# Attention-to-expert transition rework: earlier recurrent-half output products, relocated router buffers, a new weight-slot order, and filler matmuls around routing

A Trainium2 kernel in Tile, reviewed for correctness before it was run.

## The reference

~~~python
import jax, jax.numpy as jnp
from jax import lax
import numpy as np
D_MODEL = 1024
BATCH = 1
SEQ = 512
DEPTH = 1
CHUNK = 64
D_MIX = D_MODEL
D_RNN = D_MIX // 2
RNN_BLOCKS = 8
RNN_BLOCK = D_RNN // RNN_BLOCKS
CONV_WIDTH = 4
RG_C = 8.0
N_HEADS = 8
HEAD_DIM = 64
D_ATTN = N_HEADS * HEAD_DIM
IDX_HEADS = 8
IDX_DIM = 64
TOPK_KEYS_MAX = 256
Q_BLOCK = 128
N_EXPERTS = 32
TOPK_EXPERTS = 4
D_FF = D_MODEL
SWIGLU_ALPHA = 1.702
SWIGLU_LIMIT = 7.0
MOE_BLOCK = 256
EPS = 1e-6
IN_SPLITS = [D_RNN, D_RNN, D_ATTN, D_ATTN, D_ATTN, IDX_HEADS * IDX_DIM, IDX_DIM, IDX_HEADS]
D_IN = sum(IN_SPLITS)
kernel_name = "hybrid_rglru_dsa_moe_adaln"
def rms_norm(x, g):
    xf = x.astype(jnp.float32)
    y = xf * lax.rsqrt(jnp.mean(xf * xf, axis=-1, keepdims=True) + EPS)
    return (y * g.astype(jnp.float32)).astype(x.dtype)
def rg_lru_branch(xr, xg, conv_w, conv_b, w_a, b_a, w_x, b_x, lam):
    B, S, _ = xr.shape
    xc = lax.conv_general_dilated(
        xr, conv_w[:, None, :].astype(xr.dtype), window_strides=(1,),
        padding=[(CONV_WIDTH - 1, 0)], dimension_numbers=("NWC", "WIO", "NWC"),
        feature_group_count=D_RNN) + conv_b
    xb = xc.reshape(B, S, RNN_BLOCKS, RNN_BLOCK)
    r = jax.nn.sigmoid((jnp.einsum("bshi,hij->bshj", xb, w_a).reshape(B, S, D_RNN) + b_a).astype(jnp.float32))
    i = jax.nn.sigmoid((jnp.einsum("bshi,hij->bshj", xb, w_x).reshape(B, S, D_RNN) + b_x).astype(jnp.float32))
    log_a = -RG_C * r * jax.nn.softplus(-lam.astype(jnp.float32))
    a = jnp.exp(log_a)
    mult = jnp.sqrt(-jnp.expm1(2.0 * log_a))
    u = mult * i * xc.astype(jnp.float32)
    def combine(left, right):
        a1, b1 = left
        a2, b2 = right
        return a1 * a2, a2 * b1 + b2
    _, h = lax.associative_scan(combine, (a, u), axis=1)
    return (jax.nn.gelu(xg.astype(jnp.float32)) * h).astype(xr.dtype)
def dsa_attention(q, k, v, q_idx, k_idx, w_idx):
    B, S = q.shape[0], q.shape[1]
    n_sel = min(TOPK_KEYS_MAX, S // 4)
    n_qb = S // Q_BLOCK
    key_chunk = jnp.arange(S) // CHUNK
    k_idx_f = k_idx.astype(jnp.float32)
    gather = jax.vmap(lambda t, idx: t[idx])
    def to_blocks(t):
        return jnp.swapaxes(t.reshape((B, n_qb, Q_BLOCK) + t.shape[2:]), 0, 1)
    def one_block(args):
        qb, qib, wb, bi = args
        q_chunk = (bi * Q_BLOCK + jnp.arange(Q_BLOCK)) // CHUNK
        s = jnp.einsum("bqhd,bsd->bqhs", qib.astype(jnp.float32), k_idx_f) * (IDX_DIM ** -0.5)
        score = jnp.einsum("bqh,bqhs->bqs", wb.astype(jnp.float32) * (IDX_HEADS ** -0.5), jax.nn.relu(s))
        admissible = key_chunk[None, :] <= q_chunk[:, None]
        score = jnp.where(admissible[None], score, -jnp.inf)
        _, sel = lax.top_k(score, n_sel)
        valid = (sel // CHUNK) <= q_chunk[None, :, None]
        ks = gather(k, sel)
        vs = gather(v, sel)
        logits = jnp.einsum("bqhd,bqkhd->bqhk", qb, ks).astype(jnp.float32) * (HEAD_DIM ** -0.5)
        logits = jnp.where(valid[:, :, None, :], logits, -jnp.inf)
        p = jax.nn.softmax(logits, axis=-1).astype(v.dtype)
        return jnp.einsum("bqhk,bqkhd->bqhd", p, vs)
    out = lax.map(one_block, (to_blocks(q), to_blocks(q_idx), to_blocks(w_idx), jnp.arange(n_qb)))
    return jnp.swapaxes(out, 0, 1).reshape(B, S, D_ATTN)
def moe_ffn(h, w_router, b_router, w1, b1, w2, b2):
    T, D = h.shape
    logits = (h @ w_router + b_router).astype(jnp.float32)
    top_val, top_e = lax.top_k(logits, TOPK_EXPERTS)
    gates = jax.nn.softmax(top_val, axis=-1).astype(h.dtype)
    TK = T * TOPK_EXPERTS
    e_flat = top_e.reshape(TK)
    tok_flat = jnp.arange(TK, dtype=jnp.int32) // TOPK_EXPERTS
    order = jnp.argsort(e_flat, stable=True)
    e_sorted = e_flat[order]
    counts = jnp.bincount(e_flat, length=N_EXPERTS)
    group_start = jnp.cumsum(counts) - counts
    padded = (counts + MOE_BLOCK - 1) // MOE_BLOCK * MOE_BLOCK
    pad_end = jnp.cumsum(padded)
    pad_start = pad_end - padded
    dest = pad_start[e_sorted] + jnp.arange(TK, dtype=jnp.int32) - group_start[e_sorted]
    n_rows = TK + N_EXPERTS * MOE_BLOCK
    n_blocks = n_rows // MOE_BLOCK
    row_tok = jnp.full((n_rows,), T, jnp.int32).at[dest].set(tok_flat[order])
    row_gate = jnp.zeros((n_rows,), h.dtype).at[dest].set(gates.reshape(TK)[order])
    block_e = jnp.minimum(jnp.searchsorted(pad_end, jnp.arange(n_blocks, dtype=jnp.int32) * MOE_BLOCK, side="right"), N_EXPERTS - 1)
    h_pad = jnp.concatenate([h, jnp.zeros((1, D), h.dtype)], axis=0)
    def expert_block(args):
        tok, gate, e = args
        u = h_pad[tok] @ w1[e] + b1[e]
        u_glu = jnp.minimum(u[:, ::2], SWIGLU_LIMIT)
        u_lin = jnp.clip(u[:, 1::2], -SWIGLU_LIMIT, SWIGLU_LIMIT)
        act = u_glu * jax.nn.sigmoid(SWIGLU_ALPHA * u_glu) * (u_lin + 1)
        return (act @ w2[e] + b2[e]) * gate[:, None]
    y = lax.map(expert_block, (row_tok.reshape(n_blocks, MOE_BLOCK), row_gate.reshape(n_blocks, MOE_BLOCK), block_e))
    return jax.ops.segment_sum(y.reshape(n_rows, D), row_tok, num_segments=T + 1)[:T]
def hybrid_layer(x, c, w_ada, b_ada, norm1_g, w_in, conv_w, conv_b, w_rg_a, b_rg_a, w_rg_x, b_rg_x,
                 lru_lambda, q_norm_g, k_norm_g, kidx_norm_g, rg_out_g, attn_out_g, w_out, norm2_g,
                 w_router, b_router, w1, b1, w2, b2):
    B, S, D = x.shape
    mod = jax.nn.silu(c) @ w_ada + b_ada
    sh1, sc1, g1, sh2, sc2, g2 = jnp.split(mod[:, None, :], 6, axis=-1)
    h = rms_norm(x, norm1_g) * (1 + sc1) + sh1
    z = h @ w_in
    xr, xg, q, k, v, qi, ki, wi = jnp.split(z, [int(s) for s in np.cumsum(IN_SPLITS)[:-1]], axis=-1)
    y_rnn = rg_lru_branch(xr, xg, conv_w, conv_b, w_rg_a, b_rg_a, w_rg_x, b_rg_x, lru_lambda)
    q = rms_norm(q.reshape(B, S, N_HEADS, HEAD_DIM), q_norm_g)
    k = rms_norm(k.reshape(B, S, N_HEADS, HEAD_DIM), k_norm_g)
    v = v.reshape(B, S, N_HEADS, HEAD_DIM)
    qi = qi.reshape(B, S, IDX_HEADS, IDX_DIM)
    ki = rms_norm(ki, kidx_norm_g)
    y_attn = dsa_attention(q, k, v, qi, ki, wi)
    mix = jnp.concatenate([rms_norm(y_rnn, rg_out_g), rms_norm(y_attn, attn_out_g)], axis=-1) @ w_out
    x = x + g1 * mix
    h2 = rms_norm(x, norm2_g) * (1 + sc2) + sh2
    ff = moe_ffn(h2.reshape(B * S, D), w_router, b_router, w1, b1, w2, b2).reshape(B, S, D)
    return x + g2 * ff
def setup_inputs(seed: int = 0) -> dict:
    key = jax.random.key(seed)
    ks = jax.random.split(key, 26)
    f32 = jnp.float32
    L = DEPTH
    def nrm(k, shape, scale):
        return jax.random.normal(k, shape, f32) * scale
    a_c = jax.random.uniform(ks[12], (L, D_RNN), f32, 0.81, 0.998)
    sig = a_c ** (1.0 / RG_C)
    return {
        "x": nrm(ks[0], (BATCH, SEQ, D_MODEL), 1.0),
        "c": nrm(ks[1], (BATCH, D_MODEL), 1.0),
        "w_ada": nrm(ks[2], (L, D_MODEL, 6 * D_MODEL), 0.5 * D_MODEL ** -0.5),
        "b_ada": nrm(ks[3], (L, 6 * D_MODEL), 0.02),
        "norm1_g": 1.0 + nrm(ks[4], (L, D_MODEL), 0.02),
        "w_in": nrm(ks[5], (L, D_MODEL, D_IN), D_MODEL ** -0.5),
        "conv_w": nrm(ks[6], (L, CONV_WIDTH, D_RNN), CONV_WIDTH ** -0.5),
        "conv_b": nrm(ks[7], (L, D_RNN), 0.02),
        "w_rg_a": nrm(ks[8], (L, RNN_BLOCKS, RNN_BLOCK, RNN_BLOCK), RNN_BLOCK ** -0.5),
        "b_rg_a": nrm(ks[9], (L, D_RNN), 0.02),
        "w_rg_x": nrm(ks[10], (L, RNN_BLOCKS, RNN_BLOCK, RNN_BLOCK), RNN_BLOCK ** -0.5),
        "b_rg_x": nrm(ks[11], (L, D_RNN), 0.02),
        "lru_lambda": jnp.log(sig) - jnp.log1p(-sig),
        "q_norm_g": 1.0 + nrm(ks[13], (L, HEAD_DIM), 0.02),
        "k_norm_g": 1.0 + nrm(ks[14], (L, HEAD_DIM), 0.02),
        "kidx_norm_g": 1.0 + nrm(ks[15], (L, IDX_DIM), 0.02),
        "rg_out_g": 1.0 + nrm(ks[16], (L, D_RNN), 0.02),
        "attn_out_g": 1.0 + nrm(ks[17], (L, D_ATTN), 0.02),
        "w_out": nrm(ks[18], (L, D_MIX, D_MODEL), D_MIX ** -0.5),
        "norm2_g": 1.0 + nrm(ks[19], (L, D_MODEL), 0.02),
        "w_router": nrm(ks[20], (L, D_MODEL, N_EXPERTS), D_MODEL ** -0.5),
        "b_router": nrm(ks[21], (L, N_EXPERTS), 0.01),
        "w1": nrm(ks[22], (L, N_EXPERTS, D_MODEL, 2 * D_FF), D_MODEL ** -0.5),
        "b1": nrm(ks[23], (L, N_EXPERTS, 2 * D_FF), 0.02),
        "w2": nrm(ks[24], (L, N_EXPERTS, D_FF, D_MODEL), D_FF ** -0.5),
        "b2": nrm(ks[25], (L, N_EXPERTS, D_MODEL), 0.02),
    }
def reference(x, c, w_ada, b_ada, norm1_g, w_in, conv_w, conv_b, w_rg_a, b_rg_a, w_rg_x, b_rg_x,
              lru_lambda, q_norm_g, k_norm_g, kidx_norm_g, rg_out_g, attn_out_g, w_out, norm2_g,
              w_router, b_router, w1, b1, w2, b2):
    for l in range(DEPTH):
        x = hybrid_layer(x, c, w_ada[l], b_ada[l], norm1_g[l], w_in[l], conv_w[l], conv_b[l],
                         w_rg_a[l], b_rg_a[l], w_rg_x[l], b_rg_x[l], lru_lambda[l], q_norm_g[l],
                         k_norm_g[l], kidx_norm_g[l], rg_out_g[l], attn_out_g[l], w_out[l], norm2_g[l],
                         w_router[l], b_router[l], w1[l], b1[l], w2[l], b2[l])
    return x
_drawn_inputs = setup_inputs
def setup_inputs(seed=0):
    import zlib
    import numpy as np
    out = dict(_drawn_inputs(seed))
    spreads = {}
    factors = {'norm1_g': 3.487,
     'conv_b': 3.69,
     'b_rg_a': 8.0,
     'b_rg_x': 8.0,
     'q_norm_g': 8.0,
     'k_norm_g': 8.0,
     'kidx_norm_g': 4.812,
     'rg_out_g': 8.0,
     'attn_out_g': 8.0,
     'norm2_g': 3.954,
     'b_router': 7.618,
     'b1': 8.0,
     'b2': 43.744}
    for name, (base, spread) in spreads.items():
        noise = np.random.default_rng([zlib.crc32(name.encode()), seed]).standard_normal(out[name].shape)
        drawn = base * np.exp(spread * noise) if base else spread * noise
        out[name] = __import__('jax').numpy.asarray(drawn.astype(out[name].dtype))
    for name, factor in factors.items():
        out[name] = (out[name] * factor).astype(out[name].dtype)
    return out
~~~

## The kernel before

This version passed the check below.

Parts that the change does not touch are left out, as marked.

~~~python
from contextlib import ExitStack
from functools import partial
import concourse.bass as bass
import concourse.tile as tile
from concourse import mybir
from concourse._compat import with_exitstack
F32 = mybir.dt.float32
F32R = mybir.dt.float32r
BF = mybir.dt.bfloat16
I32 = mybir.dt.int32
AF = mybir.ActivationFunctionType
OP = mybir.AluOpType
AX = mybir.AxisListType
PSUM = bass.MemoryType.PSUM
DRAM = bass.MemoryType.DRAM
S, D, H, HD, E, FF = 512, 1024, 8, 64, 32, 1024
NT = S // 128
KD = D // 128
EPS = 1e-6
NEG = -1.0e30
GONE = -3.0e38
LIMIT = 7.0
GLU_MAX = 6.9999532
CAP = 128
ARENA = 191
SLOT = 16
MAGIC = float(0x5F1FFFF9)
# ... lines 28 to 30 left out
def layer(ctx, tc, x, c, w_ada, b_ada, norm1_g, w_in, conv_w, conv_b, w_rg_a, b_rg_a, w_rg_x, b_rg_x,
# ... lines 32 to 34 left out
    V, A, T, G = nc.vector, nc.scalar, nc.tensor, nc.gpsimd
# ... lines 36 to 39 left out
    const = ctx.enter_context(tc.tile_pool(name="const", bufs=1))
    dram = ctx.enter_context(tc.tile_pool(name="dram", bufs=1, space=DRAM))
    psp = ctx.enter_context(tc.tile_pool(name="psp", bufs=1, space=PSUM))
    base = (nc.sbuf_usable_end - ARENA * 1024) // 1024 * 1024
    views = {}
    h2_d = dram.tile([S, D], F32, name="h2_d")
    mod_d = dram.tile([4, D], F32, name="mod_d")
    out_rows = out[0]
    bk = [psp.tile([128, 512], F32, name=f"bank{i}") for i in range(8)]
    turn = {}
    def bank(*which):
        n = turn[which] = turn.get(which, -1) + 1
        return bk[which[n % len(which)]]
    def mem(kb, *shape, dt=F32):
        n = 1
        for d in shape:
            n *= d
        key = (kb, n, dt)
        if key not in views:
            assert kb * 1024 % 32 == 0 and kb * 1024 + n * (2 if dt == BF else 4) <= nc.sbuf_usable_end - base
            views[key] = nc.alloc_sbuf_tensor_at(f"mem{len(views)}", [128, n], dt, offset=base + int(kb * 1024)).ap()
        v = views[key]
        if len(shape) > 1:
            names = "abcd"[:len(shape)]
            v = v.rearrange(f"p ({' '.join(names)}) -> p {' '.join(names)}", **dict(zip(names, shape)))
        return v
    def pair(kb, blocks, n, per, src):
        step = per * n / 256
        raw = [mem(kb + step * j, per, n) for j in range(blocks // per)]
        for j, t in enumerate(raw):
            src(t, slice(j * per, j * per + per))
        return raw, [mem(kb + step * j, per, n, dt=F32R) for j in range(blocks // per)]
    R = [SLOT * i for i in range(7)]
    hh, hl = mem(R[5], KD, S, dt=F32R), mem(R[6], KD, S, dt=F32R)
# ... lines 74 to 77 left out
    kiwi = mem(120, NT, HD + H)
    whi_at = (121.125, 131.375)
    wrt, cs32 = mem(139.375, KD, E), mem(140.375, KD, 32)
    xn = mem(141.625, NT, D)
    xr_gx = mem(141.625, 8, S + 3)
    xrp, gx = xr_gx[:, 0:4, :], xr_gx[:, 4:8, 0:S]
    kih, kil = mem(157.75, S, dt=F32R), mem(159.75, S, dt=F32R)
    kds = mem(161.75, S)
    rls = [mem(165.75 + 2 * j, S) for j in range(2)]
    masks = mem(169.75, 1280)
    mask = [masks[:, 64 * i * (i + 1):64 * (i + 1) * (i + 2)] for i in range(NT)]
    kh = mem(141.625, H, S, dt=F32R)
    kl = mem(161.75, 4, S, dt=F32R)
    qT = mem(174.75, H, S, dt=F32R)
    Ps = [mem(121.125 + 2 * j, S) for j in range(4)]
    PTs = [mem(129.125 + 2 * j, 4, 128) for j in range(4)]
    part = mem(R[6], NT, D)
    g1r = mem(157.75, D)
    A2r, sh2r = [mem(R[3] + 8 + 4 * j, D) for j in range(2)]
    sqB = mem(137.125, 512)
    jp = mem(187, 128, dt=I32)
    G.iota(jp, pattern=[[1, 128]], base=0, channel_multiplier=-1)
    ident = const.tile([128, 128], F32)
    V.tensor_scalar(ident, jp, 0.0, None, op0=OP.is_equal)
    later = const.tile([128, 128], BF)
    V.tensor_scalar(later, jp, 0.0, None, op0=OP.is_gt)
    onesb = const.tile([128, 128], BF)
    V.memset(onesb, 1.0)
    ones = const.tile([128, 32], F32)
    V.memset(ones, 1.0)
    slots = const.tile([128, 128], BF)
    G.iota(slots, pattern=[[1, 128]], base=0, channel_multiplier=0, allow_small_or_imprecise_dtypes=True)
    tok = const.tile([128, NT], F32)
    G.iota(tok, pattern=[[128, NT]], base=0, channel_multiplier=1, allow_small_or_imprecise_dtypes=True)
    fold = const.tile([128, E], F32)
    V.tensor_add(fold, ident[:, 0:32], ident[:, 32:64])
    V.tensor_add(fold, fold, ident[:, 64:96])
    V.tensor_add(fold, fold, ident[:, 96:128])
    def rstd_of(ss, n, name, t=None):
        if t is None:
            t = const.tile([128, 3, ss.shape[-1]], F32, name=name, tag=name, bufs=2)
# ... lines 119 to 137 left out
    cc = const.tile([128, KD], F32)
# ... lines 139 to 155 left out
    def load_vki(t, ks):
        nc.sync.dma_start(t[:, :, 0:256], wi_v[:, ks, 2304:2560])
        nc.sync.dma_start(t[:, :, 256:328], wi_v[:, ks, 3072:3144])
    def load_in(kb, c0, n=512):
        return pair(kb, KD, n, 2, lambda t, ks: nc.sync.dma_start(t, wi_v[:, ks, c0:c0 + n]))
    def part_of(t, a, b):
        return [v[:, :, a:b] for v in t[0]], [v[:, :, a:b] for v in t[1]]
    ss = const.tile([128, NT], F32)
# ... lines 164 to 171 left out
    svt = const.tile([128, 67], F32)
    p0 = bank(7)
    T.transpose(p0[:, :67], sv, ident[:67, :67])
    V.tensor_copy(svt, p0[:, :67])
    bcols = svt[:, 43:67].rearrange("p (v k) -> p v k", v=3)
    cs = const.tile([128, KD], F32)
# ... lines 178 to 182 left out
    for k in range(KD):
# ... lines 184 to 187 left out
        for i in range(NT):
            T.transpose(p[:, i * 128:(i + 1) * 128], xn[:, i, k * 128:(k + 1) * 128], ident)
        (A.copy if k % 2 else V.tensor_copy)(xT[k], p)
    ada1 = mem(184.75, 512)
    V.tensor_copy(ada1, pa)
    pt = bank(7).rearrange("p (j m) -> p j m", j=4)
    for j in range(4):
        T.transpose(pt[:, j, :], ada1[:, j * 128:(j + 1) * 128], ident)
    A1 = const.tile([128, KD], F32)
    B1 = const.tile([128, KD], F32)
# ... lines 198 to 201 left out
    for k in range(KD):
        h = mem(176.75 + 2 * (k % 4), S)
        (G if k % 2 else V).tensor_scalar(h, xT[k], A1[:, k:k + 1], B1[:, k:k + 1], op0=OP.mult, op1=OP.add)
        A.activation(hh[:, k, :], xT[k], AF.Identity, scale=A1[:, k:k + 1], bias=B1[:, k:k + 1])
        V.tensor_sub(hl[:, k, :], h, hh[:, k, :])
    V.tensor_scalar(svt[:, 20:28], svt[:, 20:28], 0.5, None, op0=OP.mult)
    cw = lambda j, b: svt[:, j * 4 + b:j * 4 + b + 1]
    cb = lambda b: svt[:, 16 + b:17 + b]
    bra = lambda b: svt[:, 20 + b:21 + b]
    brx = lambda b: svt[:, 24 + b:25 + b]
    grg = lambda b: svt[:, 32 + b:33 + b]
    gat = lambda b: svt[:, 36 + b:37 + b]
    gq, gk, gki = svt[:, 40:41], svt[:, 41:42], svt[:, 42:43]
    coef = const.tile([128, 4], F32)
    A.activation(coef, svt[:, 28:32], AF.Exp, scale=-1.0)
    A.activation(coef, coef, AF.Ln, bias=1.0)
    V.tensor_scalar(coef, coef, -4.0, None, op0=OP.mult)
    npiece = [0]
    def split_in(raw, low, sub=None):
        npiece[0] += 1
        hi = mem(whi_at[(npiece[0] + 1) % 2], KD, raw[0].shape[2], dt=F32R)
        for q in range(4):
            hilo(hi[:, 2 * q:2 * q + 2], low[q], raw[q], sub)
        return hi, lambda k: low[k // 2][:, k % 2]
    def tok_piece(t, evac, sub=None):
        n = t[0][0].shape[2]
        hi, lo = split_in(*t, sub)
        for i in range(NT):
# ... lines 230 to 274 left out
    ssk = const.tile([128, NT], F32)
# ... lines 276 to 285 left out
    wis = const.tile([128, NT, H], F32)
# ... lines 287 to 304 left out
    m8s = [[const.tile([128, 8], F32, name=f"m8{i}{j}") for j in range(2)] for i in range(1, NT)]
# ... lines 306 to 321 left out
    def rg_in(b):
# ... lines 323 to 331 left out
        V.scalar_tensor_tensor(u, pi, 1.0, u, op0=OP.add, op1=OP.mult)
        A.activation(a, m, AF.Exp, scale=coef[:, b:b + 1], bias=coef[:, b:b + 1])
        A.activation(m, m, AF.Tanh, scale=coef[:, b:b + 1], bias=coef[:, b:b + 1])
        A.activation(pr, a, AF.Square)
        V.scalar_tensor_tensor(m, pr, 1.0, m, op0=OP.add, op1=OP.mult)
# ... lines 337 to 345 left out
    def modulate(st):
# ... lines 347 to 353 left out
        for k in range(KD):
            nld[0] += 1
            t = mem(ats[st][nld[0] % len(ats[st])], 2, D)
            nc.sync.dma_start(t, wa_v[:, k].rearrange("p (v n) -> p v n", v=6)[:, va:vb + 1:vb - va])
            for g in range(4):
# ... lines 359 to 371 left out
    w_xg = load_in(R[2], 512)
    halves(ch_piece, w_xr, lambda a: (ev_xr, 2 * a), G)
    w_k = load_in(R[0], 1536)
    modulate(1)
    for b in range(4):
        rg_in(b)
    halves(ch_piece, w_xg, lambda a: (ev_xg, 2 * a), G)
    rg_out()
    w_v = load_in(R[1], 2048, 256)
# ... lines 381 to 383 left out
    def norm_heads(z, name, kb, tmp):
        sa = const.tile([128, NT * H], F32, name="sa" + name)
        for i in range(NT):
            sq = tmp[i % 2].rearrange("p (h d) -> p h d", h=H)
            A.activation(sq, z[:, i].rearrange("p (h d) -> p h d", h=H), AF.Square)
            V.reduce_sum(sa[:, i * H:(i + 1) * H], sq, axis=AX.X)
        return rstd_of(sa, HD, name, mem(kb, 3, NT * H)).rearrange("p (i h) -> p i h", i=NT)
    def prep_k(pr, r):
        k2 = mem(R[4] + 8 + 4 * (pr % 2), NT, 2, 2, HD)
# ... lines 393 to 396 left out
        for s in range(2):
            a = slice(64 * s, 64 * s + 64)
            p = bank(4, 5)
            for i in range(NT):
                T.transpose(p[:, i * 128:(i + 1) * 128], k2[:, i, s].rearrange("p a d -> p (a d)"), ident)
            A.activation(kh[:, 2 * pr + s, :], p, AF.Copy, scale=gk)
            V.scalar_tensor_tensor(kl[a, pr, :], p[a], gk[a], kh[a, 2 * pr + s, :], op0=OP.mult, op1=OP.subtract)
    def prep_q(pr):
        p = bank(4, 5)
        for i in range(NT):
            T.transpose(p[:, i * 128:(i + 1) * 128], zq[:, i, pr * 128:(pr + 1) * 128], ident)
        for s in range(2):
            a, b = slice(64 * s, 64 * s + 64), slice(64 - 64 * s, 128 - 64 * s)
# ... lines 410 to 412 left out
    def rows_of(t, v):
        nc.sync.dma_start(t, at(mod_d, v * D, [[0, 128], [1, D]]))
    def split_out(a, kb, g):
        raw, low = wo[a]
        hi = mem(kb, 4, D, dt=F32R)
        for b in range(4):
            G.tensor_mul(raw[b][:, 0], raw[b][:, 0], g1r)
# ... lines 420 to 422 left out
    ssA = const.tile([128, NT], F32)
    mh, ml = mem(R[3] + 8, 4, S, dt=F32R), mem(R[4], 4, S, dt=F32R)
    def rg_half():
        p = bank(7)
        sq = mem(R[4] + 8, 4, S)
        for b in range(4):
            A.activation(sq[:, b], yR[:, b], AF.Square)
            T.matmul(p[32 * b:32 * b + 32, :], ones, sq[:, b], start=True, stop=True)
        V.tensor_copy(sq[:, 0], p)
        p = bank(7)
        for i in range(NT):
            T.matmul(p[:, i:i + 1], sq[:, 0, i * 128:(i + 1) * 128], fold[:, 0:1], start=True, stop=True)
        V.tensor_copy(ssA, p[:, 0:NT])
        r = rstd_of(ssA, 512, "rs1")
# ... lines 437 to 439 left out
        return r, wh, wl
    def rg_out_half(i, n, r, wh, wl):
        p = bank(0, 1, 2, 3)
        ns = slice(n * 512, (n + 1) * 512)
# ... lines 444 to 446 left out
        V.scalar_tensor_tensor(part[:, i, ns], p, r[:, i:i + 1], part[:, i, ns], op0=OP.mult, op1=OP.add)
    halves(tok_piece, w_k, lambda a: (ev_tok(zk, 256 * a),), G)
    rk = norm_heads(zk, "k", 191, rls)
    tok_piece(w_v, ev_tok(zv, 0))
    for pr in range(4):
        prep_k(pr, rk)
    w_q = load_in(R[2], 1024)
    wo_v = w_out[0].rearrange("(b p) n -> p b n", p=128)
    wo = [None, None]
    def load_wo(a):
        wo[a] = pair(R[2 * a], 4, D, 1, lambda t, bs: nc.sync.dma_start(t, wo_v[:, 4 * a + bs.start:4 * a + bs.stop]))
    load_wo(0)
    rows_of(g1r, 0)
    brt = const.tile([128, E], F32)
    nc.sync.dma_start(brt, at(b_router, 0, [[0, 128], [1, E]]))
    nc.sync.dma_start(wrt, w_router[0].rearrange("(p k) e -> p k e", k=KD))
    half_a = rg_half()
    halves(tok_piece, w_q, lambda a: (ev_tok(zq, 256 * a),))
    for i in range(NT):
        nc.sync.dma_start(part[:, i], x[0, i * 128:(i + 1) * 128, :])
    load_wo(1)
    rq = norm_heads(zq, "q", 191.5, [mem(174.75 + 2 * j, S) for j in range(2)])
    for i in range(NT):
        z = zq[:, i].rearrange("p (h d) -> p h d", h=H)
        (G if i % 2 else V).tensor_mul(z, z, rq[:, i, :, None].to_broadcast([128, H, HD]))
    for pr in range(4):
        prep_q(pr)
    natt = [0]
    def attend(i, between):
        n = 128 * (i + 1)
        ts = slice(i * 128, (i + 1) * 128)
        po = bank(6, 7)
        sums = const.tile([128, 2, H], F32, name="sums", tag="sums", bufs=2)
        def values(h, PT):
            for j in range(i + 1):
                T.matmul(po[:, h * HD:(h + 1) * HD], PT[:, j, :], zv[:, j, h * HD:(h + 1) * HD],
                         start=(j == 0), stop=(j == i))
        for h in range(H):
            pr, s = h // 2, h % 2
            a = slice(64 * s, 64 * s + 64)
            p = bank(0, 1, 2, 3)
            T.matmul(p[:, :n], qT[:, h, ts], kh[:, h, :n], start=True, stop=False)
            T.matmul(p[:, :n], qT[a, h, ts], kl[a, pr, :n], start=False, stop=True)
            natt[0] += 1
            P, PT = Ps[natt[0] % 4], PTs[natt[0] % 4]
            low = const.tile([128, 1], F32, name="low", tag="low", bufs=4)
            V.tensor_tensor_reduce(P[:, :n], p[:, :n], mask[i], -float(HD ** -0.5), 3.0e38, OP.add, OP.min, low)
            A.activation(P[:, :n], P[:, :n], AF.Exp, scale=-1.0, bias=low, accum_out=sums[:, 0, h:h + 1])
            if s and between:
                between.pop(0)()
            pp = bank(4, 5)
            for j in range(i + 1):
                T.transpose(pp[:, j * 128:(j + 1) * 128], P[:, j * 128:(j + 1) * 128], ident)
            (A.copy if h % 2 else V.tensor_copy)(PT[:, 0:i + 1, :], pp[:, :n].rearrange("p (j q) -> p j q", j=i + 1))
            values(h, PT)
        V.reciprocal(sums[:, 1], sums[:, 0])
        V.tensor_mul(yB[:, i].rearrange("p (h d) -> p h d", h=H), po.rearrange("p (h d) -> p h d", h=H),
                     sums[:, 1, :, None].to_broadcast([128, H, HD]))
    selb = const.tile([128, NT, E], BF)
    gts = const.tile([128, NT, E], F32)
    c0 = const.tile([128, E], F32)
    def router_weights():
        cols = const.tile([128, 2, KD], F32, name="cols2")
# ... lines 510 to 515 left out
        V.tensor_mul(wrt, wrt, cols[:, 0, :, None].to_broadcast([128, KD, E]))
    def mix_in(i):
        y = yB[:, i]
        ssB = const.tile([128, 1], F32, name="ssB", tag="ssB", bufs=2)
        A.activation(sqB, y, AF.Square, accum_out=ssB)
        r = rstd_of(ssB, 512, "rB")
        bh, bl = [mem(R[3] + 2 * j, 4, 128, dt=F32R) for j in range(2)]
        p = bank(4, 5).rearrange("p (b t) -> p b t", b=4)
        for b in range(4):
            T.transpose(p[:, b], y[:, b * 128:(b + 1) * 128], ident)
        hilo(bh, bl, p)
        return bh, bl, r
    def mix_half(i, n, bh, bl, r, wh, wl):
        p = bank(0, 1, 2, 3)
        ns = slice(n * 512, (n + 1) * 512)
        for b in range(4):
            mm3(p, bh[:, b], bl[:, b], wh[:, b, ns], wl[b][:, ns], b, 4)
        V.scalar_tensor_tensor(part[:, i, ns], p, r, part[:, i, ns], op0=OP.mult, op1=OP.add)
    h2s = [mem(kb, D) for kb in (120, 128, R[0] + 12, R[0] + 8)]
    def router_tile(i):
        o = part[:, i]
        x2T, h2 = mem(R[0] + 4 * (i % 2), KD, 128), h2s[i]
        for q in range(2):
            p = bank(4, 5)
            for k in range(4):
                T.transpose(p[:, k * 128:(k + 1) * 128], o[:, 4 * q + k::KD], ident)
            A.copy(x2T[:, 4 * q:4 * q + 4, :], p.rearrange("p (k t) -> p k t", k=4))
        ss2 = const.tile([128, 1], F32, name="ss2", tag="ss2", bufs=2)
        A.activation(h2, o, AF.Square, accum_out=ss2)
        p = bank(0, 1, 2, 3)
        for k in range(KD):
            T.matmul(p[:, :E], x2T[:, k, :], wrt[:, k, :], start=(k == 0), stop=(k == KD - 1))
        r = rstd_of(ss2, D, "r2")
        lg = const.tile([128, E], F32, name="lgr", tag="lgr", bufs=2)
        V.scalar_tensor_tensor(lg, p[:, :E], r, c0, op0=OP.mult, op1=OP.add)
        if "logits" in dbg:
            nc.gpsimd.dma_start(dbg["logits"][i * 128:(i + 1) * 128, :], lg)
        m8 = const.tile([128, 12], F32, name="m8r", tag="m8r", bufs=2)
        V.max(m8[:, 0:8], lg)
        V.tensor_scalar(m8[:, 8:12], m8[:, 0:4], -1.0, None, op0=OP.mult)
        V.memset(m8[:, 4:8], 3.0e38)
        mr = const.tile([128, E], F32, name="mr", tag="mr", bufs=2)
        V.match_replace(mr, m8[:, 0:8], lg, GONE)
        V.tensor_scalar(selb[:, i, :], mr, 0.5 * GONE, None, op0=OP.is_lt)
        st = const.tile([128, 6], F32, name="str", tag="str", bufs=2)
        A.activation(st[:, 2:6], m8[:, 0:4], AF.Exp, bias=m8[:, 8:9], accum_out=st[:, 0:1])
        A.activation(lg, lg, AF.Exp, bias=m8[:, 8:9])
        for q in range(2):
            ns = slice(q * 512, (q + 1) * 512)
            V.scalar_tensor_tensor(h2[:, ns], o[:, ns], r, A2r[:, ns], op0=OP.mult, op1=OP.mult)
            (V if q else G).tensor_add(h2[:, ns], h2[:, ns], sh2r[:, ns])
        nc.gpsimd.dma_start(h2_d[i * 128:(i + 1) * 128, :], h2)
        V.reciprocal(st[:, 1:2], st[:, 0:1])
        V.scalar_tensor_tensor(gts[:, i, :], lg, st[:, 1:2], selb[:, i, :], op0=OP.mult, op1=OP.mult)
    for r in range(16):
        for i in (2, 3):
            select(i, r)
    upto_me = mem(191.5, 128, dt=BF)
    V.tensor_sub(upto_me, onesb, later)
    rg = [partial(rg_out_half, i, n, *half_a) for i in (3, 2, 1, 0) for n in range(2)]
    attend(3, rg[0:4])
    half_b = split_out(1, R[5], gat)
    b1t = const.tile([96, 2 * FF], BF)
    for n in range(2):
        ns = slice(n * FF, (n + 1) * FF)
        b1f = mem(R[3] + 4, FF)
        for j in range(3):
            nc.sync.dma_start(b1f[32 * j:32 * j + 32], b1[0, :, ns])
        b1o = b1f[0:96].rearrange("p (f two) -> p f two", two=2)[:, :, 1]
        G.tensor_scalar(b1o, b1o, 1.0, None, op0=OP.add)
        G.tensor_copy(b1t[:, ns], b1f[0:96])
        for j in range(1, 3):
            for q in range(j, 3):
                c = slice(32 * q, 32 * q + 32)
                G.tensor_sub(b1f[c], b1f[c], b1t[c, ns])
                G.tensor_copy(b1t[c, ns], b1f[c])
    m3 = mix_in(3)
    attend(2, rg[4:6] + [partial(mix_half, 3, n, *m3, *half_b) for n in range(2)])
    m2 = mix_in(2)
    attend(1, rg[6:8] + [partial(mix_half, 2, n, *m2, *half_b) for n in range(2)])
    router_weights()
    for t, v in ((A2r, 1), (sh2r, 2)):
        rows_of(t, v)
    router_tile(3)
    m1 = mix_in(1)
    attend(0, [partial(mix_half, 1, n, *m1, *half_b) for n in range(2)])
    router_tile(2)
    m0 = mix_in(0)
    for n in range(2):
        mix_half(0, n, *m0, *half_b)
    router_tile(1)
    router_tile(0)
    BT = 32
    BLOCKS = [3, 3] + [4] * 6 + [3] * 10 + [2] * 12 + [1] * 2
    ranks = {n: [r for r in range(2, E) if BLOCKS[r] == n] for n in (1, 2, 3, 4)}
    ORDER = [0, 1] + [ranks[n].pop(0) for n in [4, 2, 3, 2, 3] * 5 + [4, 2, 1, 2, 1]]
    NBS = [BLOCKS[r] for r in ORDER]
    xgs = [mem(144, D), mem(112, D), mem(116, D)]
    xTs = [mem(124 + 4 * j, KD, CAP) for j in range(2)]
    aT = mem(132, 4, 2, 128)
    biasb = [mem(136 + 2 * j, 512) for j in range(2)]
    act = mem(140, 4, 256)
    ys = mem(120, D)
    g2h = mem(187, 512)
    b2f = mem(183, D)
    ysum = mem(189, 512)
    gT = mem(189, 128)
    nslot = [0]
    slots_at = (164, 148, R[1], R[4], R[2], R[5], R[0], R[3], R[6])
    idx_all = const.tile([128, E], I32)
    gate_h = const.tile([128, 2, E], F32)
    spread = mem(180, 256).rearrange("p (r m b t) -> p r m b t", r=2, m=2, b=2)
    foldb = const.tile([128, 2], BF)
    rpos = const.tile([128, E], F32)
    tgs = [const.tile([128, 2, 8], F32, name=f"rtg{j}") for j in range(2)]
    sels = const.tile([128, NT, E], BF)
    gtss = const.tile([128, NT, E], F32)
    perm = const.tile([128, E], F32)
    permb = const.tile([128, E], BF)
    ids = const.tile([128, E], I32)
    cnt = const.tile([128, E], F32)
    pos = const.tile([128, NT, E], F32)
    pay = const.tile([128, NT, E, 5], BF)
    gone = const.tile([128, E], F32)
    for m in range(2):
        G.tensor_copy(spread[:, :, m], ident.rearrange("p (r b t) -> p r b t", r=2, b=2))
    G.tensor_copy(foldb, fold[:, 0:2])
    for t in tgs:
        G.memset(t, 0.0)
    for i in range(NT):
        G.memset(pay[:, i, :, 0], float(i))
        G.tensor_copy(pay[:, i, :, 1], tok[:, 0:1].to_broadcast([128, E]))
    for j in range(E):
        G.memset(rpos[:, j:j + 1], float(ORDER[j]))
# ... lines 650 to 654 left out
    def places(sel, gate, c0, c1):
        n = c1 - c0
        pp, pn = bank(2, 3), bank(2, 3)
        for i in range(NT):
            c = slice(i * E, i * E + n)
            for j in range(i):
                T.matmul(pp[:, c], onesb, sel[:, j, c0:c1], start=(j == 0), stop=False)
            T.matmul(pp[:, c], later, sel[:, i, c0:c1], start=(i == 0), stop=True)
            T.matmul(pn[:, c], upto_me, sel[:, i, c0:c1], start=True, stop=(i == NT - 1))
            for j in range(i + 1, NT):
                T.matmul(pn[:, c], onesb, sel[:, j, c0:c1], start=False, stop=(j == NT - 1))
        un, df, rem = [mem(132 + 0.5 * j, NT, E)[:, :, 0:n] for j in range(3)]
        V.tensor_add(un, pn[:, :NT * E].rearrange("p (i e) -> p i e", i=NT)[:, :, 0:n], tok[:, :, None].to_broadcast([128, NT, n]))
# ... lines 668 to 670 left out
        g = gate[:, :, c0:c1]
        V.tensor_copy(pay[:, :, c0:c1, 2], g)
        V.tensor_sub(rem, g, pay[:, :, c0:c1, 2])
        V.tensor_copy(pay[:, :, c0:c1, 3], rem)
        V.tensor_sub(rem, rem, pay[:, :, c0:c1, 3])
        V.tensor_copy(pay[:, :, c0:c1, 4], rem)
    def rank_experts():
        p = bank(2, 3)
        for i in range(NT):
            T.matmul(p[32 * i:32 * i + 32, 0:128], gts[:, i, :], ident, start=True, stop=True)
        A.copy(gT, p[:, 0:128])
        pc = bank(2, 3)
        for j in range(NT):
            T.matmul(pc[:, 0:E], onesb, selb[:, j, :], start=(j == 0), stop=(j == NT - 1))
        key = mem(133.5, 3, E)
        mine = mem(134, 8)
# ... lines 687 to 692 left out
        V.tensor_scalar(key[:, 2], key[:, 0], mine[:, 1:2], None, op0=OP.is_gt)
        V.reduce_sum(mine[:, 2:3], key[:, 2], axis=AX.X)
        V.tensor_scalar(perm, rpos, mine[:, 2:3], None, op0=OP.is_equal)
        G.tensor_copy(permb, perm)
        ps = [bank(2, 3, 6, 7) for i in range(NT)]
        for i in range(NT):
            T.matmul(ps[i][:, 0:E], gT[32 * i:32 * i + 32], perm[32 * i:32 * i + 32], start=True, stop=True)
            V.tensor_copy(gtss[:, i], ps[i][:, 0:E])
        p = bank(2, 3)
        T.matmul(p[:, 0:E], tok[0:E, 0:1].to_broadcast([E, 128]), perm[0:E], start=True, stop=True)
        V.tensor_copy(ids, p[:, 0:E])
        V.tensor_scalar(sels, gtss, 0.0, None, op0=OP.is_gt)
        pc = bank(2, 3)
        for j in range(NT):
            T.matmul(pc[:, :E], onesb, sels[:, j, :], start=(j == 0), stop=(j == NT - 1))
        V.tensor_copy(cnt, pc[:, :E])
    def wslot(blocks, n, src):
        nslot[0] += 1
        kb = slots_at[(nslot[0] - 1) % len(slots_at)]
        t = [mem(kb + 8 * j, blocks, n) for j in range(2)]
        for j in range(2):
            nc.sync.dma_start(t[j], src(j))
        return t
    nroute = [0]
    def route(e0, n, place=None, load=None):
        place = place or (lambda i, e: pos[:, i, e:e + 1])
        load = load or (lambda i, e: pay[:, i, e, :])
        p = bank(4, 5)
        for e in range(e0, e0 + n):
            oh = mem(181 + e % 2, NT, CAP, dt=BF)
            for i in range(NT):
                V.tensor_scalar(oh[:, i, :], slots, place(i, e), None, op0=OP.is_equal)
            for i in range(NT):
                T.matmul(p[:, (e - e0) * 8:(e - e0) * 8 + 5], oh[:, i, :], load(i, e),
                         start=(i == 0), stop=(i == NT - 1))
        v = const.tile([128, 8, 5], F32, name="rtv", tag="rtv", bufs=2)
        nroute[0] += 1
# ... lines 730 to 736 left out
        for r in range(2):
            T.matmul(p[:, 8 * r:8 * r + 8], spread[:, r].rearrange("p m b t -> p (m b t)"), tg[:, 1], start=True, stop=True)
        V.tensor_copy(gate_h[:, :, e0:e0 + n], p[:, 0:16].rearrange("p (r e) -> p r e", r=2)[:, :, 0:n])
    def gather(r, to, nb):
# ... lines 741 to 743 left out
    def turn_x(j, frm, nb):
        n = BT * (4 if nb == 3 else nb)
        for q in range(2):
            p = bank(4, 5).rearrange("p (k t) -> p k t", k=4)
            for k in range(4):
                T.transpose(p[:, k, 0:n], xgs[frm][0:n, 4 * q + k::KD], ident[0:n, 0:n])
            (V.tensor_copy if q else A.copy)(xTs[j % 2][:, 4 * q:4 * q + 4, 0:n], p[:, :, 0:n])
    def select_x(n):
        oh = mem(134.25, NT, n)
        for i in range(NT):
            V.tensor_scalar(oh[:, i], slots[:, 0:n], pos[:, i, 0:1], None, op0=OP.is_equal)
        for q in range(2):
            p = bank(4, 5).rearrange("p (k t) -> p k t", k=4)
            for k in range(4):
                for i in range(NT):
                    T.matmul(p[:, k, 0:n], h2s[i][:, 4 * q + k::KD], oh[:, i], start=(i == 0), stop=(i == NT - 1))
            (V.tensor_copy if q else A.copy)(xTs[0][:, 4 * q:4 * q + 4, 0:n], p[:, :, 0:n])
    def bias(j, col):
        p = bank(4, 5)
        for n in range(4):
            T.matmul(p[32 * n:32 * n + 32, :], col[0:96].to_broadcast([96, 32]), b1t[:, n * 512:(n + 1) * 512], start=True, stop=True)
        A.copy(biasb[j % 2], p)
    def load_up(src):
        return [t for q in range(4) for t in wslot(1, 2 * FF, lambda j: src[:, 2 * q + j:2 * q + j + 1, :])]
    def load_down(src):
        return [t for q in range(2) for t in wslot(2, D, lambda j: src[:, 2 * q + j])]
    def up(j, w, nb):
        xT = xTs[j % 2]
        for k in range(KD):
            for b in range(nb):
                for n in range(4):
                    T.matmul(bk[b][32 * n:32 * n + 32, :], xT[:, k, BT * b:BT * b + BT], w[k][:, 0, n * 512:(n + 1) * 512],
                             start=(k == 0), stop=(k == KD - 1))
    def glu(j, nb):
        for b in range(nb):
            V.tensor_add(bk[b], bk[b], biasb[j % 2])
            u = bk[b].rearrange("p (f two) -> p f two", two=2)
            A.activation(act[:, b], u[:, :, 0], AF.Gelu_apprx_sigmoid)
            V.tensor_scalar(u[:, :, 1], u[:, :, 1], LIMIT + 1.0, 1.0 - LIMIT, op0=OP.min, op1=OP.max)
            V.scalar_tensor_tensor(act[:, b], act[:, b], GLU_MAX, u[:, :, 1], op0=OP.min, op1=OP.mult)
    def turn_act(nb):
        for r in range((nb + 1) // 2):
            p = bank(4, 5).rearrange("p (b c t) -> p b c t", b=2, c=2)
            m = min(2, nb - 2 * r)
            for b in range(m):
                for c in range(2):
                    T.transpose(p[:, b, c], act[:, 2 * r + b, c::2], ident)
            (V.tensor_copy if r else A.copy)(aT[:, 2 * r:2 * r + m], p[:, 0:m])
    def down(w, nb):
        for n in range(4):
            for c in range(2):
                for b in range(nb // 2 * 2):
                    for m in range(2):
                        o = 64 * m + 32 * (b % 2)
                        T.matmul(bk[6 + b // 2][o:o + 32, :], aT[:, b, c, BT * n:BT * n + BT],
                                 w[n][:, c, m * 512:(m + 1) * 512], start=(n + c == 0), stop=(n == 3 and c == 1))
            if nb % 2:
                for c in range(2):
                    for m in range(2):
                        o = 64 * m + 32 * c
                        T.matmul(bk[6 + nb // 2][o:o + 32, :], aT[:, nb - 1, c, BT * n:BT * n + BT],
                                 w[n][:, c, m * 512:(m + 1) * 512], start=(n == 0), stop=(n == 3))
    def add_out(j, nb):
        for h in range((nb + 1) // 2):
            for m in range(2):
                p, ns = bk[6 + h], slice(m * 512, (m + 1) * 512)
                a = slice(64 * m, 64 * m + 64)
                if nb - 2 * h == 1:
                    a, c1 = slice(64 * m, 64 * m + 32), slice(64 * m + 32, 64 * m + 64)
                    A.copy(ysum[a], p[c1])
                    V.tensor_add(ysum[a], p[a], ysum[a])
                    p = ysum
                V.scalar_tensor_tensor(ys[64 * h:64 * h + a.stop - a.start, ns], p[a], gate_h[a, h, j:j + 1], g2h[a],
                                       op0=OP.mult, op1=OP.mult)
        a = slice(0, BT * nb)
        G.indirect_dma_start(out=out_rows, out_offset=bass.IndirectOffsetOnAxis(ap=idx_all[a, j:j + 1], axis=0),
                             in_=ys[a], in_offset=None, compute_op=OP.add)
    def gated_bias():
        g2r = mem(120, D)
        nc.sync.dma_start(g2r, at(mod_d, 3 * D, [[0, 128], [1, D]]))
        V.tensor_mul(b2f, b2f, g2r)
        for n in range(2):
            ns = slice(n * 512, (n + 1) * 512)
            for i in range(NT):
                p = bank(3, 6, 7)
                T.matmul(p, gT[32 * i:32 * i + 32], b2f[32 * i:32 * i + 32, ns], start=True, stop=True)
                V.tensor_add(part[:, i, ns], part[:, i, ns], p)
        for i in range(NT):
            nc.scalar.dma_start(out_rows[i * 128:(i + 1) * 128, :], part[:, i])
    w1_of = lambda e: w1[0, e].rearrange("e (p k) n -> p (e k) n", k=KD)
    w2_of = lambda e: w2[0, e].rearrange("e (n p c) d -> p (e n) c d", n=4, c=2)
    whose = {}
    def expert(j):
        if j < 2:
            return slice(j, j + 1)
        if j not in whose:
            whose[j] = nc.values_load(ids[0:1, j:j + 1], engines=[mybir.EngineType.SP], min_val=0, max_val=E - 1)
        return bass.ds(whose[j], 1)
    bias_col = lambda j: foldb[:, j:j + 1] if j < 2 else permb[:, j:j + 1]
    xg_of = lambda j: 2 - j if j < 2 else (j - 2) % 3
    places(selb, gts, 0, 2)
    select_x(BT * NBS[0])
    route(0, 2)
    gather(1, xg_of(1), NBS[1])
    bias(0, bias_col(0))
    rank_experts()
    places(sels, gtss, 2, E)
    route(2, 2)
    for j in range(E + 1):
        nb = NBS[j] if j < E else 0
        if j + 2 < E:
            gather(j + 2, xg_of(j + 2), NBS[j + 2])
        if j < E:
            w = load_up(w1_of(expert(j)))
            up(j, w, nb)
            glu(j, nb)
        if j + 1 < E:
            turn_x(j + 1, xg_of(j + 1), NBS[j + 1])
            bias(j + 1, bias_col(j + 1))
        if j == 0:
            gated_bias()
        if j:
            down(load_down(w2_of(expert(j - 1))), NBS[j - 1])
# ... lines 867 to 871 left out
    nb = const.tile([128, E], F32)
    upto = const.tile([128, E], F32)
# ... lines 874 to 883 left out
    more = const.tile([128, 1], I32)
    V.tensor_copy(more, upto[:, E - 1:E])
    now = const.tile([128, 1], F32)
    V.memset(now, 0.0)
    selb1 = const.tile([128, 1], BF)
    blocks = nc.values_load(more[0:1, 0:1], min_val=0, max_val=E * S // CAP)
    with tc.For_i(0, blocks, 1):
        col = const.tile([128, 6], F32)
        ei = const.tile([128, 1], I32)
# ... lines 893 to 913 left out
        for i in range(NT):
# ... lines 915 to 917 left out
            for m in range(5):
                V.tensor_mul(wk, hot, pay[:, i, :, m])
                V.reduce_sum(col[:, 1:2], wk, axis=AX.X)
                if m < 2:
                    V.tensor_copy(payE[:, i, m:m + 1], col[:, 1:2])
                else:
                    V.tensor_scalar(payE[:, i, m:m + 1], col[:, 1:2], todo[:, i:i + 1], None, op0=OP.mult)
        V.tensor_scalar(posE, posE, col[:, 5:6], None, op0=OP.subtract)
        ev = nc.values_load(ei[0:1, 0:1], engines=[mybir.EngineType.SP], min_val=0, max_val=E - 1)
        route(0, 1, lambda i, e: posE[:, i:i + 1], lambda i, e: payE[:, i, :])
        gather(0, 0, 4)
        turn_x(0, 0, 4)
        bias(0, selb1)
        up(0, load_up(w1_of(bass.ds(ev, 1))), 4)
        glu(0, 4)
# ... lines 933 to 935 left out
_INS = ['x', 'c', 'w_ada', 'b_ada', 'norm1_g', 'w_in', 'conv_w', 'conv_b', 'w_rg_a', 'b_rg_a', 'w_rg_x', 'b_rg_x',
        'lru_lambda', 'q_norm_g', 'k_norm_g', 'kidx_norm_g', 'rg_out_g', 'attn_out_g', 'w_out', 'norm2_g',
        'w_router', 'b_router', 'w1', 'b1', 'w2', 'b2']
def kernel(**inputs):
# ... lines 940 to 944 left out
    for name in _INS:
        a = np.ascontiguousarray(inputs[name])
        arrays[f"in_{name}_dram"] = a
        args.append(nc.dram_tensor(f"in_{name}_dram", a.shape, mybir.dt.from_np(a.dtype), kind="ExternalInput").ap())
    args.append(nc.dram_tensor("out_0_dram", (1, S, D), F32, kind="ExternalOutput").ap())
# ... lines 950 to 954 left out
~~~

## The change

The change shortens the stretch between attention and the first expert. Four of the recurrent-half output products move ahead of query preparation, and the router's buffers move so that the first weight slots free up sooner. `wslot` now fills the earliest-free regions first and keeps `R[6]`, which holds `part`, out of the first eight loads. Short runs of throwaway matmuls into bank 1 keep TensorE busy through router and routing gaps, and expert 0's bias product is issued before `route(0, 2)`.

~~~diff
--- before.py
+++ after.py
@@ -92,9 +92,9 @@
     Ps = [mem(121.125 + 2 * j, S) for j in range(4)]
     PTs = [mem(129.125 + 2 * j, 4, 128) for j in range(4)]
     part = mem(R[6], NT, D)
     g1r = mem(157.75, D)
-    A2r, sh2r = [mem(R[3] + 8 + 4 * j, D) for j in range(2)]
+    A2r, sh2r = [mem(R[0] + 8 + 4 * j, D) for j in range(2)]
     sqB = mem(137.125, 512)
     jp = mem(187, 128, dt=I32)
     G.iota(jp, pattern=[[1, 128]], base=0, channel_multiplier=-1)
     ident = const.tile([128, 128], F32)
@@ -464,8 +464,11 @@
     halves(tok_piece, w_q, lambda a: (ev_tok(zq, 256 * a),))
     for i in range(NT):
         nc.sync.dma_start(part[:, i], x[0, i * 128:(i + 1) * 128, :])
     load_wo(1)
+    rg = [partial(rg_out_half, i, n, *half_a) for i in (3, 2, 1, 0) for n in range(2)]
+    for f in rg[0:4]:
+        f()
     rq = norm_heads(zq, "q", 191.5, [mem(174.75 + 2 * j, S) for j in range(2)])
     for i in range(NT):
         z = zq[:, i].rearrange("p (h d) -> p h d", h=H)
         (G if i % 2 else V).tensor_mul(z, z, rq[:, i, :, None].to_broadcast([128, H, HD]))
@@ -530,17 +533,22 @@
         ns = slice(n * 512, (n + 1) * 512)
         for b in range(4):
             mm3(p, bh[:, b], bl[:, b], wh[:, b, ns], wl[b][:, ns], b, 4)
         V.scalar_tensor_tensor(part[:, i, ns], p, r, part[:, i, ns], op0=OP.mult, op1=OP.add)
-    h2s = [mem(kb, D) for kb in (120, 128, R[0] + 12, R[0] + 8)]
+    h2s = [mem(kb, D) for kb in (120, 128, 144, R[0] + 4)]
+    def dense(a, b, n):
+        for j in range(n):
+            T.matmul(bk[1][:, 0:b.shape[1]], a, b, start=True, stop=True)
     def router_tile(i):
         o = part[:, i]
-        x2T, h2 = mem(R[0] + 4 * (i % 2), KD, 128), h2s[i]
+        x2T, h2 = mem((116, 112, R[0], R[0])[i], KD, 128), h2s[i]
         for q in range(2):
             p = bank(4, 5)
             for k in range(4):
                 T.transpose(p[:, k * 128:(k + 1) * 128], o[:, 4 * q + k::KD], ident)
             A.copy(x2T[:, 4 * q:4 * q + 4, :], p.rearrange("p (k t) -> p k t", k=4))
+        if i < 2:
+            dense(ident, x2T[:, 0:4].rearrange("p k t -> p (k t)"), 3)
         ss2 = const.tile([128, 1], F32, name="ss2", tag="ss2", bufs=2)
         A.activation(h2, o, AF.Square, accum_out=ss2)
         p = bank(0, 1, 2, 3)
         for k in range(KD):
@@ -571,10 +579,9 @@
         for i in (2, 3):
             select(i, r)
     upto_me = mem(191.5, 128, dt=BF)
     V.tensor_sub(upto_me, onesb, later)
-    rg = [partial(rg_out_half, i, n, *half_a) for i in (3, 2, 1, 0) for n in range(2)]
-    attend(3, rg[0:4])
+    attend(3, rg[4:6])
     half_b = split_out(1, R[5], gat)
     b1t = const.tile([96, 2 * FF], BF)
     for n in range(2):
         ns = slice(n * FF, (n + 1) * FF)
@@ -589,11 +596,11 @@
                 c = slice(32 * q, 32 * q + 32)
                 G.tensor_sub(b1f[c], b1f[c], b1t[c, ns])
                 G.tensor_copy(b1t[c, ns], b1f[c])
     m3 = mix_in(3)
-    attend(2, rg[4:6] + [partial(mix_half, 3, n, *m3, *half_b) for n in range(2)])
+    attend(2, rg[6:7] + [partial(mix_half, 3, n, *m3, *half_b) for n in range(2)])
     m2 = mix_in(2)
-    attend(1, rg[6:8] + [partial(mix_half, 2, n, *m2, *half_b) for n in range(2)])
+    attend(1, rg[7:8] + [partial(mix_half, 2, n, *m2, *half_b) for n in range(2)])
     router_weights()
     for t, v in ((A2r, 1), (sh2r, 2)):
         rows_of(t, v)
     router_tile(3)
@@ -620,9 +627,10 @@
     b2f = mem(183, D)
     ysum = mem(189, 512)
     gT = mem(189, 128)
     nslot = [0]
-    slots_at = (164, 148, R[1], R[4], R[2], R[5], R[0], R[3], R[6])
+    slots_at = (R[1], 164, 148, R[4], R[3], R[2], R[5], R[0])
+    slot_of = lambda n: slots_at[n] if n < 8 else (slots_at + (R[6],))[(n - 8) % 9]
     idx_all = const.tile([128, E], I32)
     gate_h = const.tile([128, 2, E], F32)
     spread = mem(180, 256).rearrange("p (r m b t) -> p r m b t", r=2, m=2, b=2)
     foldb = const.tile([128, 2], BF)
@@ -707,9 +715,9 @@
             T.matmul(pc[:, :E], onesb, sels[:, j, :], start=(j == 0), stop=(j == NT - 1))
         V.tensor_copy(cnt, pc[:, :E])
     def wslot(blocks, n, src):
         nslot[0] += 1
-        kb = slots_at[(nslot[0] - 1) % len(slots_at)]
+        kb = slot_of(nslot[0] - 1)
         t = [mem(kb + 8 * j, blocks, n) for j in range(2)]
         for j in range(2):
             nc.sync.dma_start(t[j], src(j))
         return t
@@ -818,9 +826,9 @@
         a = slice(0, BT * nb)
         G.indirect_dma_start(out=out_rows, out_offset=bass.IndirectOffsetOnAxis(ap=idx_all[a, j:j + 1], axis=0),
                              in_=ys[a], in_offset=None, compute_op=OP.add)
     def gated_bias():
-        g2r = mem(120, D)
+        g2r = mem(116, D)
         nc.sync.dma_start(g2r, at(mod_d, 3 * D, [[0, 128], [1, D]]))
         V.tensor_mul(b2f, b2f, g2r)
         for n in range(2):
             ns = slice(n * 512, (n + 1) * 512)
@@ -840,13 +848,15 @@
             whose[j] = nc.values_load(ids[0:1, j:j + 1], engines=[mybir.EngineType.SP], min_val=0, max_val=E - 1)
         return bass.ds(whose[j], 1)
     bias_col = lambda j: foldb[:, j:j + 1] if j < 2 else permb[:, j:j + 1]
     xg_of = lambda j: 2 - j if j < 2 else (j - 2) % 3
+    dense(onesb, selb.rearrange("p i e -> p (i e)"), 8)
     places(selb, gts, 0, 2)
+    dense(onesb, pay.rearrange("p i e c -> p (i e c)")[:, 0:512], 6)
     select_x(BT * NBS[0])
+    bias(0, bias_col(0))
     route(0, 2)
     gather(1, xg_of(1), NBS[1])
-    bias(0, bias_col(0))
     rank_experts()
     places(sels, gtss, 2, E)
     route(2, 2)
     for j in range(E + 1):
~~~

## The check

The check is the build for the chip, then a run in the instruction-level simulator with its race detector on. The run must end, and the outputs must be finite and agree with the reference within bounds. The ways it can end:

A. it passes
B. a data race: two accesses to the same memory (SBUF, PSUM or DRAM) that nothing orders, a PSUM bank conflict among them
C. a semaphore race: a wait that different increments can meet, or an increment or clear that is not ordered with a wait and can change what the wait sees
D. deadlock or hang: instructions wait on each other for ever, whether the build finds the cycle, the simulator stops, or the run times out
E. NaN or inf turns up in an output or on the way
F. wrong values: finite, but they differ from the reference by more than the check allows
G. a read of memory that was never written or still holds another tile's data, or an access out of bounds
H. the build refuses the kernel: no space, an operand or instruction that the hardware rules do not allow, or a check of the builder such as low-precision accumulation
I. the chip stops the program with an error

## The review, before the run

Arena addresses below are in KiB.

**Moved router buffers**
- `A2r, sh2r` now sit at 8–16, inside the `wo[0]` area at 0–16. The last reader there is `rg[7]`, called in `attend(1)`. `rows_of` is written after that, so this is safe.
- `router_tile(3)` and `router_tile(2)` put x2T at 0–4. `h2s[3]` is 4–8. Neither overlaps `A2r` or `sh2r`.
- `h2s[2]` at 144–148 overlaps `kh` (141.625–157.625), which `attend(0)` still reads. `router_tile(2)` comes after `attend(0)`, so this is safe.
- x2T for tiles 1 and 0 uses 112 and 116, after `mix_in(0)` and all attention. `gather(1)` overwrites 112 only later.
- `g2r` at 116 is `xgs[2]`. Expert 0 uses `select_x`, and `xg_of(4)` is the first gather into 116, at j=2. This is safe.

**Recurrent products**
- `rg[0:4]`, `rg[4:6]`, `rg[6:7]` and `rg[7:8]` run each of the eight exactly once.
- Each `attend` pops at four odd heads, and the lists hold 2, 3, 3 and 2 entries.
- `part` is loaded before `rg[0:4]`, and every tile is complete before its `router_tile`.

**Weight slots**
- Loads 0–7 take the eight listed regions. Load 8 returns to `R[1]` after `up(0)`, and `R[6]` first appears at load 16.
- `gated_bias` has stored `part` in j=0, before that. Each load is consumed before its slot returns in program order.

**Bias move**
- `bias(0, …)` needs only `foldb` and `b1t`. It writes 136–138, clear of `select_x`'s `oh` at 134.25–135.75.

**Bank 1**
- Every earlier `bank(0, 1, 2, 3)` result has its reader before the `dense` call in program order.
- `up` later restarts bank 1 with `start=(k == 0)` over all partitions and columns, so filler results cannot reach the output. Shapes are at most 512 fp32 columns.

**Operands of the filler matmuls**
- `dense(ident, x2T[:, 0:4]…)` follows the copy of the first four chunks, so it is initialised.
- `dense(onesb, selb…, 8)` is safe, because all four router tiles have written `selb`.
- `dense(onesb, pay.rearrange("p i e c -> p (i e c)")[:, 0:512], 6)` is the place that deserves the least trust.

`pay` is `[128, NT, E, 5]`, 640 elements per partition. Setup writes component 0 (`G.memset(pay[:, i, :, 0], float(i))`) and component 1 for all experts. Components 2, 3 and 4 are written only by `places`, through `pay[:, :, c0:c1, 2]` and its siblings. At this point only `places(selb, gts, 0, 2)` has run, so those components exist for columns 0 and 1 alone. Columns 2–31 wait for `places(sels, gtss, 2, E)`, which follows `rank_experts()`.

The 512-element window covers i=0, 1 and 2 entirely plus the first 32 elements of i=3. Each full i holds 30 × 3 = 90 unwritten elements. The tail of i=3 adds 12, from experts 2–5. That gives 282 of the 512 moving columns never written.

The tile has its own name in a `bufs=1` pool, so no earlier data lies under it. The scheduler cannot defer the read, because the later `places` writes must wait for it. The earlier kernel read `pay` only for filled columns, so it needed no clearing. The lines left out after the `rpos` loop most likely load `b2f` and `g2h`, and the diff adds no memset.

The simulator fills unwritten memory with NaN, so TensorE reads NaN here and puts it in bank 1. Being a discarded product does not help if the read itself, or a non-finite intermediate, is refused. The fault could be reported as NaN on the way, but its cause is the unwritten read. The kernel passes only if a hidden line clears `pay` or nothing inspects intermediates.

Chances: A 14%, B 3%, C 1%, D 2%, E 30%, F 3%, G 44%, H 2%, I 1%.

Forecast: G

## The result

The version read memory that it had not written, or went out of bounds.

~~~text
RuntimeError: Attempt to read data for sbuf tensor pay_2970 (id: 249) accessed memory that's partially uninitialized
~~~

## The repair

A later version passed the same check. Against the failing version:

~~~diff
--- before.py
+++ after.py
@@ -845,19 +845,18 @@
         if j < 2:
             return slice(j, j + 1)
         if j not in whose:
             whose[j] = nc.values_load(ids[0:1, j:j + 1], engines=[mybir.EngineType.SP], min_val=0, max_val=E - 1)
         return bass.ds(whose[j], 1)
     bias_col = lambda j: foldb[:, j:j + 1] if j < 2 else permb[:, j:j + 1]
     xg_of = lambda j: 2 - j if j < 2 else (j - 2) % 3
     dense(onesb, selb.rearrange("p i e -> p (i e)"), 8)
     places(selb, gts, 0, 2)
-    dense(onesb, pay.rearrange("p i e c -> p (i e c)")[:, 0:512], 6)
     select_x(BT * NBS[0])
     bias(0, bias_col(0))
     route(0, 2)
     gather(1, xg_of(1), NBS[1])
     rank_experts()
     places(sels, gtss, 2, E)
     route(2, 2)
     for j in range(E + 1):
         nb = NBS[j] if j < E else 0
~~~

## Why

The fault is in one added line:

`dense(onesb, pay.rearrange("p i e c -> p (i e c)")[:, 0:512], 6)`

`dense` issues `T.matmul(bk[1][:, 0:b.shape[1]], a, b, start=True, stop=True)`. The whole slice is therefore the moving operand, and all 512 columns are read on all 128 partitions.

`pay` is `const.tile([128, NT, E, 5], BF)` with NT = 4 and E = 32. Each token tile i takes 32 × 5 = 160 elements, and a partition holds 640. The setup loop writes component 0 with `G.memset(pay[:, i, :, 0], float(i))` and component 1 with the copy of `tok`, for every expert column. Components 2, 3 and 4 are written in `places`, for example by `V.tensor_copy(pay[:, :, c0:c1, 2], g)`, and only for columns c0 to c1.

In code order, the only call of `places` before the filler line is `places(selb, gts, 0, 2)`. It fills components 2 to 4 of columns 0 and 1. The other 30 columns are filled by `places(sels, gtss, 2, E)`, which stands after `rank_experts()`.

The window 0:512 covers i = 0, 1 and 2 (480 elements) and the first 32 elements of i = 3.
- Each full i has 30 × 3 = 90 elements not yet written, so three give 270.
- The 32 elements of i = 3 are columns 0 to 5 and components 0 and 1 of column 6. Columns 2 to 5 add 4 × 3 = 12.
- In all, 282 of the 512 elements per partition are unwritten and 230 are written.

That fits the message, which names `pay_2970` and calls the memory "partially uninitialized". Tile cannot save the read by moving it behind the second `places`. That call overwrites bytes the filler reads, so its writes must follow the read.

The reads of `pay` printed in the earlier version stay inside what is filled. `route(0, 2)` loads `pay[:, i, e, :]` for columns 0 and 1 only. `route(2, 2)` and the tail loop come after the second `places`. For these reads the tile did not need to be cleared.

The repair deletes this one call and changes nothing else. That is a cure for the read: no remaining printed line touches those elements before they are written. Nothing the kernel computes is lost, since the product in bank 1 has no reader. What goes is the stretch of TensorE activity those six matmuls gave, and no timing is shown. Clearing the whole of `pay` before the setup loop fills it would be another way to keep the filler; that is not run.

The rest of the change had nothing to do with this failure. The later version keeps the moved `A2r`, `sh2r`, `h2s` and x2T, the `slot_of` order, the earlier `rg[0:4]`, the earlier `bias(0, bias_col(0))` and the other two `dense` calls, and it passed. `dense(onesb, selb..., 8)` has the same form and is sound because the four `router_tile` calls have written all of `selb`.

The message does not give the line or engine of the read, nor which of the six matmuls met it. The one-line repair that passed settles which call it was.

## On a chip

Wrong output is not to be expected on a chip, though this was not run: by the code nothing reads the filler's bank 1 result, and `up` for expert 0, with `NBS[0]` = 3, rewrites all of `bk[1]` beginning with `start=(k == 0)`. The Trainium skill's page "PSUM — Partial Sum Buffer" says that such a first matmul overwrites what it writes, whatever stood there, so leftover bits in `pay` would stay out of the sum. Nothing shown covers any other effect of feeding stray bit patterns to the array.

## The review in hindsight

The review named the line, the tensor and the letter. The deciding step was to ask which parts of `pay` have a writer before the filler: "Components 2, 3 and 4 are written only by `places`". It set that against the one call made by then, `places(selb, gts, 0, 2)`, and counted the 282 columns of the window that no write had reached. It also closed one way out, a reordering of the read behind the later writes.

It gave NaN 30%, on the idea that "TensorE reads NaN here and puts it in bank 1". The run stopped at the attempt to read, so the failure reported was the refused read. That affects only the spread of the odds.

## What to carry to other kernels

A matmul whose result is thrown away still reads its operands, so a filler or warm-up matmul needs fully written inputs like any other. When a change adds a read of a whole tile that was until then read only in slices, list the writers that stand before it in code order and count the elements they cover. A tile filled column by column or component by component is not initialised because some of it is. Flattening it with `rearrange` and cutting a round window such as 0:512 hides which parts are missing.
